# A change to a kernel

A Trainium2 kernel in raw Bass. Each change is traced through the code before it is run; then its result is given, and at the end why.

## The inputs

From the reference program:

~~~python
D_MODEL = 1024
BATCH = 1
SEQ = 128
DEPTH = 2
DEC_BATCH = 1
DEC_SEQ = 256
PAST_LEN = 128
GRID_W = 64
HEAD_DIM = 64
A_HEADS = 6
A_WIDTH = A_HEADS * HEAD_DIM
LORA_W = 64
LORA_A = 64
LORA_G = 128
N_DIR = 2
DECAY_SCALE = 0.606531
B_Q_HEADS = 6
B_KV_HEADS = 2
B_WIDTH = B_Q_HEADS * HEAD_DIM
KV_WIDTH = B_KV_HEADS * HEAD_DIM
ROPE_THETA = 10000.0
Q_BLOCK = 128
POOL_WINDOWS = (2, 4, 8, 16)
C_GROUPS = 4
C_GROUP_W = 64
C_WIDTH = C_GROUPS * C_GROUP_W
MIX_WIDTH = A_WIDTH + B_WIDTH + C_WIDTH
IN_SPLITS = (A_WIDTH, A_WIDTH, A_WIDTH, N_DIR * LORA_W, N_DIR * LORA_A, LORA_G,
             B_WIDTH, KV_WIDTH, KV_WIDTH, C_WIDTH)
IN_COLS = sum(IN_SPLITS)
N_GROUPS = 4
EXP_PER_GROUP = 4
N_EXPERTS = N_GROUPS * EXP_PER_GROUP
TOP_K_INNER = 2
D_EXPERT = 256
ALPHA = (2 * DEPTH) ** 0.25
BETA = (8 * DEPTH) ** -0.25
LN_EPS = 1e-5
GN_EPS = 64e-5
QK_EPS = 1e-6
kernel_name = "hybrid_rwkv7_gqa_pool_hmoe_diffusion_step"
F32 = jnp.float32
~~~

The reference program's inputs, by name, type and shape:

~~~text
x_prompt: float32 [1, 128, 1024]
x_sample: float32 [1, 256, 1024]
state_rwkv: float32 [1, 2, 2, 6, 64, 64]
cache_k: float32 [1, 2, 128, 2, 64]
cache_v: float32 [1, 2, 128, 2, 64]
c: float32 [1, 1024]
c_ctx: float32 [1024]
w_in: float32 [2, 1024, 2432]
w_out: float32 [2, 1024, 1024]
w_mod: float32 [2, 1024, 6144]
b_mod: float32 [2, 6144]
ln1_g: float32 [2, 1024]
ln1_b: float32 [2, 1024]
ln2_g: float32 [2, 1024]
ln2_b: float32 [2, 1024]
rw_w0: float32 [2, 2, 384]
rw_w2: float32 [2, 2, 64, 384]
rw_a0: float32 [2, 2, 384]
rw_a2: float32 [2, 2, 64, 384]
rw_g2: float32 [2, 128, 384]
rw_kk: float32 [2, 384]
rw_ka: float32 [2, 384]
rw_rk: float32 [2, 6, 64]
rw_gn_g: float32 [2, 384]
rw_gn_b: float32 [2, 384]
q_norm: float32 [2, 64]
k_norm: float32 [2, 64]
pool_w: float32 [2, 4, 64, 64]
pool_scale: float32 [2, 256]
rt_grp_w: float32 [2, 1024, 4]
rt_grp_b: float32 [2, 4]
rt_exp_w: float32 [2, 1024, 16]
rt_exp_b: float32 [2, 16]
moe_w1: float32 [2, 16, 1024, 256]
moe_w3: float32 [2, 16, 1024, 256]
moe_w2: float32 [2, 16, 256, 1024]
~~~

## The kernel

This version passes the check below. Parts that the changes do not touch are left out, as marked.

~~~python
from contextlib import ExitStack
import numpy as np
import concourse.bass as bass
from concourse import mybir
ALU = mybir.AluOpType
ACT = mybir.ActivationFunctionType
AX = mybir.AxisListType
F32 = mybir.dt.float32
U8 = mybir.dt.uint8
P = 128
DEPTH = 2
D = 1024
# ... lines 13 to 15 left out
NT = T // P
GRID_W = 64
HD = 64
AH = 6
NJ = AH // 2
# ... lines 21 to 27 left out
DECAY = 0.606531
LN_EPS, GN_EPS, QK_EPS = 1e-5, 64e-5, 1e-6
LEVELS = 7
# ... lines 31 to 41 left out
ORDER = [("mod", 0, i) for i in range(N_MOD)]
# ... lines 43 to 47 left out
PLACE = {item: n for n, item in enumerate(ORDER)}
# ... lines 49 to 52 left out
def item_dmas(item):
    kind, _, i = item
    return 4 if kind == "out" else 7 if kind == "in" and i == 0 else 2
def landed_value(n):
    return sum(16 * item_dmas(ORDER[m]) for m in range(n % RING, n + 1, RING))
def constants():
    f = np.float32
    ident = np.eye(P, dtype=f)
# ... lines 61 to 77 left out
    def band(length):
        out = np.zeros((4, length, length), f)
        tt = np.arange(length)
        for g, w in enumerate(POOL_WINDOWS):
# ... lines 82 to 88 left out
    s, tt = np.arange(P)[:, None], np.arange(P)[None, :]
    strict = np.stack([s < tt, s > tt], 1).astype(f)
    incl = np.stack([s <= tt, s >= tt], 1).astype(f)
    level = np.zeros((P, LEVELS, 3, P), f)
    for k in range(LEVELS):
# ... lines 94 to 98 left out
    mats = np.concatenate([ident, ones_d, head_ones, rot, rope.reshape(P, -1), strict.reshape(P, -1),
                           incl.reshape(P, -1), first.reshape(P, -1), slots], 1)
# ... lines 101 to 103 left out
def build(nc, a, out):
    y_prompt, y_sample, new_state, new_k, new_v = out
    with ExitStack() as ctx:
# ... lines 107 to 110 left out
        bank = [ctx.enter_context(nc.psum_tensor(f"bank{i}", [P, 512], F32)) for i in range(8)]
# ... lines 112 to 117 left out
        ident, ones_d, head_ones, rot = const(P), const(P), const(P), const(P)
        rope_cos, rope_sin = const(DEC), const(DEC)
        strict = const(2 * P).rearrange("p (d n) -> p d n", d=2)
        incl = const(2 * P).rearrange("p (d n) -> p d n", d=2)
        first = const(NT * 4).rearrange("p (t n) -> p t n", t=NT)
        slots = const(P)
        lev = sb("lev", [P, LEVELS, 3, P], U8)
# ... lines 125 to 148 left out
        def view(*shape):
            n = int(np.prod(shape))
            v = region[:, off[0]:off[0] + n]
            off[0] += n
            assert off[0] <= REGION, off[0]
            if len(shape) == 2:
                v = v.rearrange("p (a b) -> p a b", a=shape[0])
            if len(shape) == 3:
                v = v.rearrange("p (a b c) -> p a b c", a=shape[0], b=shape[1])
            return v
        r_t = view(NJ, T)
        kk_t = view(NJ, T)
        v_t = view(NJ, T)
        kd_t = view(2, NJ, T)
        b_t = view(2, NJ, T)
        run = view(2 * NJ * NT, P + 1)
        lo_g = view(T)
        v_tok = view(NT, NJ * P)
        y_t = view(NJ, T)
        centre = view(2 * NJ * NT)
        edge = view(2 * NJ * NT)
        shared = off[0]
        x_m = view(NJ, 4, P)
        xt_m = view(NJ, 4, P)
        at_m = view(NJ, 4, P)
# ... lines 174 to 182 stand in the diff
        s_t = view(NJ, 2, P)
        s_hat = view(NJ, 2, P)
        s_new = view(2, P)
        off[0] = shared
        k_t = view(NJ, T)
        lo_w = view(T)
        lo_a = view(T)
        qk = view(4, T)
        qk_s = view(4, T)
        rs = view(4, T)
        kr = view(NJ, T)
        vp = view(NT, T)
# ... lines 195 to 229 left out
        level = view(LEVELS * 3 * P)
# ... lines 231 to 244 left out
        st_mm, tok_mm, inv_mm, t_mm, x_mm = sem("st_mm"), sem("tok_mm"), sem("inv_mm"), sem("t_mm"), sem("x_mm")
        msc_mm, rhs_mm, sa_mm, ys_mm = sem("msc_mm"), sem("rhs_mm"), sem("sa_mm"), sem("ys_mm")
# ... lines 247 to 255 left out
        pool_cp, poolw_cp = sem("pool_cp"), sem("poolw_cp")
        edge_up, exp_up, st_cp, tok_cp, t_cp = sem("edge_up"), sem("exp_up"), sem("st_cp"), sem("tok_cp"), sem("t_cp")
        rhs_cp, sa_cp, so_cp = sem("rhs_cp"), sem("sa_cp"), sem("so_cp")
        gn_rt, gn_sq, ln_sq, ln_rt = sem("gn_rt"), sem("gn_sq"), sem("ln_sq"), sem("ln_rt")
        modr_cp, modt_cp = sem("modr_cp"), sem("modt_cp")
# ... lines 261 to 268 left out
        scaled_up, at_up, x_up, shat_up = sem("scaled_up"), sem("at_up"), sem("x_up"), sem("shat_up")
        msc_up, ys_up, state_up = sem("msc_up"), sem("ys_up"), sem("state_up")
# ... lines 271 to 273 left out
        x_init = sem("x_init")
        def tiles(s):
            return ((0, 0), (1, 2), (2, 1))[s]
        def tc(t):
            return slice(t * P, (t + 1) * P)
# ... lines 279 to 282 left out
        def quad(ap):
            return ap.rearrange("p (d e) n -> p d e n", d=2)
        def bank4(b):
            return bank[b][:, :].rearrange("p (q n) -> p q n", q=4)
        XL = 2 * NJ * (LEVELS - 2) + NJ
        def xi(l, s, k, j, which):
            base = (l * 3 + s) * XL
            if k < LEVELS - 1:
                return base + (k - 1) * 2 * NJ + 2 * j + which + 1
            return base + (LEVELS - 2) * 2 * NJ + j + 1
        def used(n):
            kind, l, i = ORDER[n]
            if kind == "mod":
                return mod_mm, N_MOD * l + i + 1
            if kind == "in":
                return front_mm, FRONT * l + 3 * (i + 1) + 1
            if kind == "out":
# ... lines 300 to 309 left out
        def _(sp):
            def item(n, first_expert=None):
                kind, l, i = ORDER[n]
# ... lines 313 to 321 left out
                if kind == "mod":
                    halves(w.rearrange("p (c n) -> p c n", c=KT),
                           a["w_mod"][l].rearrange("(c p) n -> p c n", p=P)[:, :, i * 512:(i + 1) * 512])
                elif kind == "in" and i == 0:
# ... lines 326 to 332 left out
                elif kind == "in":
# ... lines 334 to 336 left out
                elif kind == "out":
# ... lines 338 to 348 left out
                else:
                    job, m = divmod(i, JOB_ITEMS)
                    e0 = EPG * job if first_expert is None else first_expert
                    if m < EPG:
                        dst = w.rearrange("p (c n) -> p c n", c=KT)
                        for half, name in enumerate(("moe_w1", "moe_w3")):
                            sp.dma_start(dst[:, :, half * DE:(half + 1) * DE],
# ... lines 356 to 366 left out
            while n < len(ORDER):
                kind, l, i = ORDER[n]
                if kind != "job" or i < OVER * JOB_ITEMS:
# ... lines 370 to 387 left out
        def _(pool):
            pool.dma_start(level, a["level"]).then_inc(level_in, 16)
            for l in range(DEPTH):
# ... lines 391 to 411 left out
                pool.wait_ge(u_up, 2 * KT * l + KT)
                pool.dma_start(bands, a["bands"]).then_inc(bands_in, 16)
                pool.wait_ge(front_cp, FRONT * l + 5)
                pool.dma_start(new_v[0, l].rearrange("t h c -> t (h c)"), vp[:, 0, 0:P]).then_inc(v_out, 16)
                pool.wait_ge(kh_cp, l + 1)
                pool.dma_start(new_k[0, l].rearrange("t h c -> t (h c)"), kh_out).then_inc(k_out, 16)
                for s in range(3):
                    n = l * 3 + s
                    if s == 0:
                        pool.wait_ge(poolw_cp, 2 * (l + 1))
                        pool.wait_ge(bonus_up, NJ * (l + 1))
# ... lines 423 to 431 stand in the diff
                    for e in range(2):
                        dst = new_state[0, l, d].rearrange("(j e) v k -> e v j k", e=2)[e]
                        pool.dma_start(dst, state_out[e * HD:(e + 1) * HD, :, d, e * HD:(e + 1) * HD]).then_inc(s_out, 16)
            for t in range(NT):
                pool.wait_ge(tail_cp, 2 * (t + 1))
                dst = y_prompt[0] if t == 0 else y_sample[0, (t - 1) * P:t * P]
                pool.dma_start(dst, y_out[:, t, :]).then_inc(y_out_s, 16)
            pool.wait_ge(v_out, 16 * DEPTH)
            pool.wait_ge(k_out, 16 * DEPTH)
            pool.wait_ge(s_out, 64 * DEPTH)
            pool.wait_ge(y_out_s, 16 * NT)
        @block.tensor
        def _(pe):
            def item_in(kind, l, i):
                n = PLACE[kind, l, i]
                pe.wait_ge(slot_in[n % RING], landed_value(n))
                return ring[:, n % RING, :]
            def attention(l):
# ... lines 450 to 465 left out
                def turn(i):
# ... lines 467 to 471 left out
                    for c in range(1 if t == 0 else 3):
                        last = pe.transpose(bank[2 + i % 2][:, tc(c)], prob[:, i % 2, tc(c)], ident)
                    last.then_inc(pt_mm, 1)
                def outs(i):
# ... lines 476 to 485 left out
                    for c, vals in enumerate(values):
# ... lines 487 to 497 left out
            def pooling(l):
# ... lines 499 to 503 left out
                        src = slice(P + (2 * c + g) * HD, P + (2 * c + g + 1) * HD)
                        pe.matmul(dst[:, 0:P], vp[:, 0, src], band_p[:, 2 * c + g, :], start=True, stop=True)
                        for k in range(2):
                            last = pe.matmul(dst[:, P:T], vp[:, 1 + k, src], band_s[:, 2 * (2 * c + g) + k, :],
                                             start=(k == 0), stop=(k == 1))
                    last.then_inc(pool_mm, 1)
                for c in range(2):
                    pe.wait_ge(pool_cp, 2 * l + c + 1)
                    for g in range(2):
                        rows_g = slice(g * HD, (g + 1) * HD)
                        last = pe.matmul(bank[6 + c][rows_g, 0:T], pool_w[rows_g, c, :], pool_d[rows_g, c, :],
                                         start=True, stop=True)
# ... lines 516 to 521 stand in the diff
                        for q in range(3):
# ... lines 523 to 538 stand in the diff
                            rows_e = slice(e * HD, (e + 1) * HD)
                            al, be = scaled[rows_e, 1, j, tc(d)], scaled[rows_e, 2, j, tc(d)]
                            lhs, rhs = (al, be) if q < 2 else (be, al)
# ... lines 542 to 547 stand in the diff
                            mod_rows(l + 1, 4 * s + k - 2)
                        if k >= 3:
                            mod_turn(l + 1, 4 * s + k - 3)
                    for j in range(NJ):
                        if k == 1:
                            pe.wait_ge(at_up, NJ * (n + 1))
                        else:
                            pe.wait_ge(x_up, xi(l, s, k - 1, j, 1))
# ... lines 556 to 561 stand in the diff
                            for q in range(4):
                                last = pe.matmul(bank[j][:, tc(q)], xt_m[:, j, q, :], t_m[:, j, q, :], start=True, stop=True)
                            last.then_inc(x_mm, 1)
                        for q in range(4):
                            last = pe.matmul(bank[3 + j][:, tc(q)], t_m[:, j, q, :], xt_m[:, j, q, :], start=True, stop=True)
                        last.then_inc(x_mm, 1)
                if l + 1 < DEPTH:
# ... lines 569 to 574 stand in the diff
                    for m, (kl, kr_) in enumerate(((3, 1), (2, 0), (3, 0))):
                        for d in range(2):
                            for e in range(2):
                                rows_e = slice(e * HD, (e + 1) * HD)
                                last = pe.matmul(bank[2 * (m // 2) + e][:, tc(2 * (m % 2) + d)],
                                                 scaled[rows_e, kl, j, tc(d)], scaled[rows_e, kr_, j, tc(d)],
                                                 start=True, stop=True)
                                if d == 1:
                                    last.then_inc(msc_mm, 1)
                def rhs_of(j):
                    pe.wait_ge(msc_up, 3 * (NJ * n + j) + 1)
                    pe.wait_ge(shat_up, n + 1)
                    if n * NJ + j > 0:
                        pe.wait_ge(rhs_cp, NJ * n + j)
                    for d in range(2):
                        t = tiles(s)[d]
                        pe.matmul(bank[6][:, tc(d)], scaled[:, 1, j, tc(d)], s_hat[:, j, d, :], start=True, stop=False,
# ... lines 592 to 598 stand in the diff
                def solve(j):
                    pe.wait_ge(rhs_cp, NJ * n + j + 1)
                    if n * NJ + j > 0:
                        pe.wait_ge(sa_cp, NJ * n + j)
                    for q in range(4):
                        col = slice(q * HD, (q + 1) * HD)
                        last = pe.matmul(bank[7][:, col], xt_m[:, j, q, :], r_s[:, col], start=True, stop=True)
                    last.then_inc(sa_mm, 1)
                def outputs(j):
                    b = 4 + j % 2
                    pe.wait_ge(sa_cp, NJ * n + j + 1)
                    pe.wait_ge(msc_up, 3 * (NJ * n + j) + 3)
                    if j == 2:
                        pe.wait_ge(ys_up, NJ * n + 1)
                    for d in range(2):
                        t = tiles(s)[d]
                        pe.matmul(bank[b][:, tc(d)], s_hat[:, j, d, :], scaled[:, 0, j, tc(d)], start=True, stop=False,
                                  skip_group_check=True)
# ... lines 617 to 625 stand in the diff
                        last = pe.matmul(dst, tok_m[:, 0, j, tc(d)], sa_s[:, tc(d)], start=False, stop=True,
                                         skip_group_check=True)
# ... lines 628 to 640 stand in the diff
                        for q in range(3):
                            jd = 3 * d2 + q
                            last = pe.transpose(bank[6 + d2][:, tc(q)], s_t[:, jd // 2, jd % 2, :], ident)
                        last.then_inc(so_mm, 1)
            def mod_rows(l, i):
                m = N_MOD * l + i
                w = item_in("mod", l, i).rearrange("p (c n) -> p c n", c=KT)
                if m > 0:
                    pe.wait_ge(modr_cp, m)
                for c in range(KT):
                    for q in range(4):
                        last = pe.matmul(bank[6][CTILE * q:CTILE * (q + 1), 0:P], cond[:, c, :], w[:, c, tc(q)],
                                         start=(c == 0), stop=(c == KT - 1))
                last.then_inc(mod_mm, 1)
            def mod_turn(l, i):
# ... lines 656 to 659 left out
                pe.transpose(bank[7][:, 0:P], mod_row, ident).then_inc(modt_mm, 1)
# ... lines 661 to 668 left out
            for l in range(DEPTH):
                pe.transpose(bank[l][:, 0:n_par(l)], rows[0:n_par(l), l, :],
                             ident[0:n_par(l), 0:n_par(l)]).then_inc(head_mm, 1)
            pe.wait_ge(x_in_s, 16 * NT)
            for t in range(NT):
                for half in range(2):
                    for q in range(4):
                        last = pe.transpose(bank[2 + 2 * t + half][:, tc(q)], x_in[:, t, tc(4 * half + q)], ident)
                    last.then_inc(head_mm, 1)
            for l in range(DEPTH):
# ... lines 679 to 725 left out
                for j in range(NJ):
                    dst = front_bank()
                    for t in range(NT):
                        last = pe.transpose(dst[:, tc(t)], v_tok[:, t, tc(j)], ident)
                    last.then_inc(front_mm, 1)
                pe.wait_ge(front_cp, FRONT * (l + 1))
                pe.transpose(bank[0][:, 0:P], ctx_k[:, :], ident).then_inc(ckt_mm, 1)
                pe.wait_ge(qk_up, l + 1)
                pe.transpose(bank[1][:, 0:P], qk[:, 3, 0:P], ident).then_inc(khead_mm, 1)
# ... lines 735 to 757 left out
                pe.wait_ge(poolw_cp, 2 * (l + 1))
# ... lines 759 to 779 left out
                for g in range(2 * NT):
                    t, half = g // 2, g % 2
                    for q in range(4):
                        last = pe.transpose(bank[g][:, tc(q)], u[:, 4 * half + q, tc(t)], ident)
                    last.then_inc(utok_mm, 1)
                pe.wait_ge(onehot_up, l + 1)
                for t in range(NT + 1):
                    dst = bank[6][:, 4 * t:4 * t + 4]
                    parts = [(strict[:, 0, :], t)] if t < NT else []
                    for before in range(t):
                        parts += [(incl[:, 0, :], before), (strict[:, 1, :], before)]
                    for i, (ones, of) in enumerate(parts):
                        last = pe.matmul(dst, ones, group_1h[:, of, :], start=(i == 0), stop=(i == len(parts) - 1))
                last.then_inc(rank_mm, 1)
                def prepare(job):
# ... lines 795 to 804 left out
                    for t in range(NT):
                        pe.transpose(bank[7][:, tc(t)], sel[:, b, t, :], ident)
# ... lines 807 to 821 left out
                def turn(job, j):
# ... lines 823 to 826 left out
                    for f in range(2):
                        last = pe.transpose(bank[4][:, tc(f)], hs[:, j % 2, tc(f)], ident)
                    last.then_inc(ht_mm, 1)
                def down(job):
                    jn = JOBS * l + job
                    pe.wait_ge(ys_cp, 2 * jn)
                    for pair in range(2):
                        w = item_in("job", l, JOB_ITEMS * job + EPG + pair).rearrange("p (f n) -> p f n", f=4)
                        pe.wait_ge(ht_cp, EPG * jn + 2 * pair + 2)
                        for f in range(4):
                            for half in range(2):
                                last = pe.matmul(bank[5 + half][:, :], hid[:, job % 2, 4 * pair + f, :],
                                                 w[:, f, 512 * half:512 * half + 512],
# ... lines 840 to 882 left out
            for t in range(NT):
                for half in range(2):
                    for q in range(4):
                        last = pe.transpose(bank[2 * t + half][:, tc(q)], h[:, 4 * half + q, tc(t)], ident)
                    last.then_inc(tail_mm, 1)
        @block.scalar
        def _(act):
            def copy(dst, src):
                return act.activation(dst, src, ACT.Copy)
# ... lines 892 to 895 left out
            for s, name in enumerate(("c_ctx", "c")):
# ... lines 897 to 915 left out
            for l in range(DEPTH):
                act.wait_ge(head_mm, l + 1)
                copy(par[:, l, 0:n_par(l)], bank[l][:, 0:n_par(l)]).then_inc(head_cp, 1)
# ... lines 919 to 923 left out
            for g in range(2 * NT):
                t, half = g // 2, g % 2
                act.wait_ge(head_mm, DEPTH + g + 1)
                copy(h[:, 4 * half:4 * half + 4, tc(t)], bank4(2 + g)).then_inc(head_cp, 1)
            act.wait_ge(set_up, 1)
            def mod_rows(l, i):
# ... lines 930 to 932 left out
                copy(mod_row, bank[6][:, 0:P]).then_inc(modr_cp, 1)
            def mod_turned(l, i):
                act.wait_ge(modt_mm, N_MOD * l + i + 1)
                copy(mod_raw[:, 4 * i:4 * i + 4, :],
# ... lines 937 to 940 left out
            def front(l):
# ... lines 942 to 948 left out
                jobs += [(r_t[:, j, :], ACT.Copy) for j in range(NJ)]
# ... lines 950 to 954 left out
                for d in range(2):
                    for j in range(NJ):
                        for dst, col in ((rate, W0), (b_t, A0)):
                            act.activation(dst[:, d, j, :], arrived(n), ACT.Sigmoid,
                                           bias=par[:, l, col + 3 * d + j:col + 3 * d + j + 1]).then_inc(front_cp, 1)
                            n += 1
                for m in range(4):
                    act.activation(rs[:, m, :], arrived(n), ACT.Sqrt, bias=eps[:, 0:1], scale=1.0 / HD).then_inc(front_cp, 1)
# ... lines 963 to 966 left out
                for j in range(NJ):
                    copy(v_t[:, j, :], arrived(n)).then_inc(front_cp, 1)
                    n += 1
            def attention(l):
                def width(i):
                    return P if i < AH else T
                def exps(i):
                    n = 18 * l + i
                    act.wait_ge(max_up, n + 1)
                    if i >= 2:
                        act.wait_ge(pt_mm, n - 1)
                    act.activation(prob[:, i % 2, 0:width(i)], bank[i % 2][:, 0:width(i)], ACT.Exp,
                                   bias=stat[:, 0, i:i + 1], scale=HD ** -0.5,
                                   accum_out=stat[:, 1, i:i + 1]).then_inc(prob_up, 1)
                def turned(i):
# ... lines 982 to 984 left out
                        act.wait_ge(o_mm, n - 1)
                    copy(prob_t[:, i % 2, 0:width(i)], bank[2 + i % 2][:, 0:width(i)]).then_inc(pt_cp, 1)
                def heads(t):
                    act.wait_ge(o_mm, 18 * l + AH * (t + 1))
                    copy(mixed[:, NJ:2 * NJ, tc(t)],
                         bank[4 + t][:, 0:T].rearrange("p (j n) -> p j n", j=NJ)).then_inc(o_cp, 1)
                for i in range(19):
                    if i < 18:
                        exps(i)
                    if i >= 1:
                        turned(i - 1)
# ... lines 996 to 1022 stand in the diff
                            mod_rows(l + 1, 4 * s + k - 2)
                        if k >= 3:
                            mod_turned(l + 1, 4 * s + k - 3)
# ... lines 1026 to 1036 stand in the diff
                    for d2 in range(2):
                        act.wait_ge(so_mm, 2 * l + d2 + 1)
                        copy(state_out[:, :, :, :].rearrange("p j d n -> p (j d) n")[:, 3 * d2:3 * d2 + 3, :],
                             bank4(6 + d2)[:, 0:3, :]).then_inc(so_cp, 1)
            def norm(l, which):
                n = 2 * l + which
                for c in range(KT):
                    act.wait_ge(xc_up, KT * n + c + 1)
                    act.activation(sq[:, c, :], h[:, c, :], ACT.Square).then_inc(ln_sq, 1)
                act.wait_ge(ln_mm, 2 * n + 2)
                act.activation(rstd, bank[5][:, 0:T], ACT.Sqrt, bias=eps[:, 2:3]).then_inc(ln_rt, 1)
            for l in range(DEPTH):
                front(l)
                act.wait_ge(ckt_mm, l + 1)
                copy(ckt, bank[0][:, 0:P]).then_inc(ckt_cp, 1)
                act.wait_ge(khead_mm, l + 1)
                copy(kh_out, bank[1][:, 0:P]).then_inc(kh_cp, 1)
                attention(l)
                for c in range(2):
                    act.wait_ge(pool_mm, 2 * l + c + 1)
                    copy(pool_d[:, c, :], bank[6 + c][:, 0:T]).then_inc(pool_cp, 1)
                for c in range(2):
                    act.wait_ge(poolw_mm, 2 * l + c + 1)
                    act.activation(mixed[:, 2 * NJ + c, :], bank[6 + c][:, 0:T], ACT.Copy,
                                   scale=par[:, l, PSC + c:PSC + c + 1]).then_inc(poolw_cp, 1)
                act.wait_ge(rates_up, l + 1)
                act.activation(edge, centre, ACT.Exp, scale=-DECAY).then_inc(edge_up, 1)
# ... lines 1064 to 1071 left out
                for j in range(NJ):
                    act.wait_ge(gn_mm, 2 * NJ * l + NJ + j + 1)
                    act.activation(gn_r[:, j, :], bank[j][:, 0:T], ACT.Sqrt, bias=eps[:, 1:2],
                                   scale=1.0 / HD).then_inc(gn_rt, 1)
                norm(l, 0)
                for g in range(2 * NT):
                    t, half = g // 2, g % 2
                    act.wait_ge(utok_mm, 2 * NT * l + g + 1)
                    copy(u_tok[:, t, 512 * half:512 * half + 512], bank[g][:, :]).then_inc(utok_cp, 1)
                act.wait_ge(d_up, 2 * l + 1)
                act.activation(g4[1], g4[0], ACT.Exp).then_inc(gexp_up, 1)
                act.wait_ge(d_up, 2 * l + 2)
                act.activation(g1[1], g1[0], ACT.Exp).then_inc(e2_up, 1)
                def prepared(job):
                    jn, b = JOBS * l + job, job % 2
                    for half in range(2):
                        act.wait_ge(xg_mm, 2 * jn + half + 1)
                        copy(xs[:, b, 4 * half:4 * half + 4, :], bank4(2 + half)).then_inc(xg_cp, 1)
                    act.wait_ge(misc_mm, jn + 1)
                    copy(sel_t[:, b, :], bank[7][:, 0:T])
                    copy(gates[:, b, :], bank[7][:, T:T + EPG]).then_inc(misc_cp, 1)
# ... lines 1093 to 1098 left out
                def turned(job, j):
                    act.wait_ge(ht_mm, EPG * (JOBS * l + job) + j + 1)
                    copy(hid[:, job % 2, 2 * j:2 * j + 2, :], bank4(4)[:, 0:2, :]).then_inc(ht_cp, 1)
                def down(job):
                    jn = JOBS * l + job
                    act.wait_ge(down_mm, 2 * jn + 2)
                    for half in range(2):
                        copy(ys[:, 512 * half:512 * half + 512], bank[5 + half][:, :]).then_inc(ys_cp, 1)
# ... lines 1107 to 1129 left out
            for g in range(2 * NT):
                t, half = g // 2, g % 2
                act.wait_ge(tail_mm, g + 1)
                copy(y_out[:, t, 512 * half:512 * half + 512], bank[g][:, :]).then_inc(tail_cp, 1)
        @block.vector
        def _(dve):
            steps = [0]
            def mark(ins):
                steps[0] += 1
                ins.then_inc(vec_step, 1)
                return steps[0]
            def after(n=None):
                dve.wait_ge(vec_step, steps[0] if n is None else n)
            def link(ins):
                mark(ins)
                after()
            tt, ts, stt = dve.tensor_tensor, dve.tensor_scalar, dve.scalar_tensor_tensor
# ... lines 1147 to 1152 left out
            link(dve.tensor_copy(lev[:, :, :, :].rearrange("p a b n -> p (a b n)"), level))
            def modulate(l, which):
                base = 24 * which
                for c in range(KT):
                    for g, (lo, hi) in enumerate(STREAMS):
# ... lines 1158 to 1160 left out
            def residual(l, c, base, psum, done):
                for g, (lo, hi) in enumerate(STREAMS):
                    last = stt(h[:, c, lo:hi], psum[:, lo:hi], mod[:, base + c, g:g + 1], h[:, c, lo:hi],
                               ALU.mult, ALU.add)
                last.then_inc(done, 1)
            def norm(l, which):
# ... lines 1167 to 1175 left out
                for c in range(KT):
                    mark(stt(h[:, c, :], h[:, c, :], par[:, l, g0 + c:g0 + c + 1], rstd, ALU.mult, ALU.mult))
# ... lines 1178 to 1181 left out
            def front(l):
# ... lines 1183 to 1185 left out
                dve.memset(run[:, :, 0:1], 0.0)
                dve.wait_ge(front_cp, base + 19)
                for j in range(NJ):
                    last = ts(kk_t[:, j, :], k_t[:, j, :], par[:, l, KKP + j:KKP + j + 1], None, ALU.mult)
                link(last)
                tt(kr, kk_t, kk_t, ALU.mult).then_inc(kk_sq, 1)
                dve.wait_ge(front_cp, base + 31)
                for d in range(2):
                    for j in range(NJ):
                        for t in range(NT):
                            src = rate[:, d, j, tc(t)]
                            last = dve.tensor_tensor_scan(run[:, 9 * d + 3 * j + t, 1:P + 1], src, src, 0.0,
                                                          ALU.add, ALU.max)
                link(last)
                link(ts(centre, run[:, :, P], 0.5, None, ALU.mult))
                tt(run, run, centre.unsqueeze(2).broadcast_to([P, 2 * NJ * NT, P + 1]), ALU.subtract).then_inc(rates_up, 1)
                for d in range(2):
                    for j in range(NJ):
                        last = ts(kd_t[:, d, j, :], b_t[:, d, j, :], par[:, l, KAP + j:KAP + j + 1],
                                  one_less_ka[:, j:j + 1], ALU.mult, ALU.add)
                link(last)
                for d in range(2):
                    last = tt(kd_t[:, d], kd_t[:, d], k_t, ALU.mult)
# ... lines 1209 to 1211 left out
                for m in range(4):
                    col = QN if m < 3 else KN
                    last = stt(qk[:, m, :], qk[:, m, :], par[:, l, col:col + 1], rs[:, m, :], ALU.mult, ALU.mult)
# ... lines 1215 to 1218 left out
                link(tt(kk_t, kk_t, y_t, ALU.mult))
                for d in range(2):
                    mark(tt(b_t[:, d], b_t[:, d], kk_t, ALU.mult))
                link(tt(kr, kd_t[:, 0], kd_t[:, 1], ALU.add))
                for j in range(NJ):
                    last = stt(kr[:, j, :], r_t[:, j, :], par[:, l, RKP + j:RKP + j + 1], kr[:, j, :], ALU.mult, ALU.mult)
                last.then_inc(bonus_in, 1)
                dve.wait_ge(qk_up, l + 1)
                mark(tt(rs[:, :, P:T], qk[:, :, P:T], rope_cos.unsqueeze(1).broadcast_to([P, 4, DEC]), ALU.mult))
# ... lines 1228 to 1233 left out
            def attention(l):
                def maxima(i):
                    w = P if i < AH else T
                    dve.wait_ge(score_mm, 18 * l + i + 1)
                    link(dve.tensor_reduce(stat[:, 2, i:i + 1], bank[i % 2][:, 0:w], AX.X, ALU.max, negate=True))
                    ts(stat[:, 0, i:i + 1], stat[:, 2, i:i + 1], HD ** -0.5, None, ALU.mult).then_inc(max_up, 1)
                def normal(i):
                    w = P if i < AH else T
                    dve.wait_ge(prob_up, 18 * l + i + 1)
                    link(dve.reciprocal(stat[:, 2, i:i + 1], stat[:, 1, i:i + 1]))
                    ts(prob[:, i % 2, 0:w], prob[:, i % 2, 0:w], stat[:, 2, i:i + 1], None, ALU.mult).then_inc(pn_up, 1)
                for i in range(19):
                    if i < 18:
# ... lines 1247 to 1254 stand in the diff
                    dve.wait_ge(st_cp, 2 * (l + 1))
                dve.wait_ge(edge_up, l + 1)
                for d in range(2):
                    t = tiles(s)[d]
                    for j in range(NJ):
# ... lines 1260 to 1284 stand in the diff
                            dve.wait_ge(x_mm, xi(l, s, k, j, 0))
                            dve.copy_predicated(quad(x_m[:, j]), both(lev[:, k, 0:2, :]), quad(bank4(j))).then_inc(x_up, 1)
# ... lines 1287 to 1296 stand in the diff
                    b = 4 + j % 2
                    dve.wait_ge(ys_mm, NJ * n + j + 1)
                    for d in range(2):
                        t = tiles(s)[d]
                        dst = y_t[:, j, tc(t)]
                        if s == 1 or (s == 0 and d == 0):
                            link(dve.tensor_copy(dst, bank[b][:, tc(d)]))
                        else:
                            link(tt(dst, dst, bank[b][:, tc(d)], ALU.add))
                    for d in range(2):
                        i = 9 * d + 3 * j + tiles(s)[d]
                        last = stt(s_new[:, d, :], bank[b][:, tc(2 + d)], edge[:, i:i + 1], head_ones, ALU.mult, ALU.mult)
                    last.then_inc(ys_up, 1)
                    dve.wait_ge(ys_up, NJ * n + j + 1)
                    for d in range(2):
# ... lines 1312 to 1322 stand in the diff
                    dve.wait_ge(gn_mm, 2 * NJ * l + j + 1)
                    stt(y_t[:, j, :], bank[j][:, 0:T], -1.0 / HD, y_t[:, j, :], ALU.mult, ALU.add).then_inc(gn_c, 1)
                dve.wait_ge(gn_rt, NJ * (l + 1))
                link(dve.reciprocal(gn_r, gn_r))
                link(tt(y_t, y_t, gn_r, ALU.mult))
                for j in range(NJ):
                    last = ts(y_t[:, j, :], y_t[:, j, :], par[:, l, GNG + j:GNG + j + 1], par[:, l, GNB + j:GNB + j + 1],
                              ALU.mult, ALU.add)
                link(last)
                link(tt(y_t, y_t, v_t, ALU.add))
                for j in range(NJ):
                    dve.wait_ge(g_mm, NJ * l + j + 1)
                    tt(mixed[:, j, :], y_t[:, j, :], bank[3 + j][:, 0:T], ALU.mult).then_inc(mixa_up, 1)
            def route(l):
# ... lines 1337 to 1365 left out
                link(stt(gm, oh1, -1e30, ls, ALU.mult, ALU.add))
# ... lines 1367 to 1383 left out
                mark(tt(oh1, oh1, wide(p1), ALU.mult))
# ... lines 1385 to 1390 left out
                link(stt(nb, size, 2 * P + 0.5, nb, ALU.is_gt, ALU.add))
# ... lines 1392 to 1395 left out
                link(stt(more, rank, 2 * P - 0.5, more, ALU.is_gt, ALU.add))
# ... lines 1397 to 1399 left out
                link(stt(code, more, -float(P), rank1, ALU.mult, ALU.add))
                link(ts(ids, first[:, 0, :], -float(EPG), float(EPG * NG), ALU.mult, ALU.add))
                link(dve.tensor_copy(plan_f[:, 0:1], upto[:, 3:4]))
                for over in range(2):
                    link(stt(over_codes[:, :, over], at_over, over + 1.0, code, ALU.is_equal, ALU.mult))
                    link(ts(here, base, over + 0.5, None, ALU.is_lt))
                    link(stt(here, upto, over + 0.5, here, ALU.is_gt, ALU.mult))
# ... lines 1407 to 1418 left out
            def experts(l):
                def hidden(job, j):
# ... lines 1421 to 1426 left out
                    stt(hs[:, j % 2, :], silu[:, j % 2, :], gates[:, job % 2, j:j + 1], bank[j % 2][:, DE:2 * DE],
# ... lines 1428 to 1454 left out
            for l in range(DEPTH):
# ... lines 1456 to 1459 left out
                for which in range(2):
                    lo = 24 * which
                    mark(ts(mod[:, lo + 8:lo + 16, :], mod[:, lo + 8:lo + 16, :], 1.0, None, ALU.add))
                    mark(ts(mod[:, lo + 16:lo + 24, :], mod[:, lo + 16:lo + 24, :], 1.0 / ALPHA, None, ALU.mult))
# ... lines 1464 to 1473 left out
                dve.wait_ge(poolw_cp, 2 * (l + 1))
# ... lines 1475 to 1492 left out
def kernel(**inputs):
# ... lines 1494 to 1498 left out
    aps = {name: nc.dram_tensor(f"in_{name}", v.shape, mybir.dt.from_np(v.dtype), kind="ExternalInput").ap()
           for name, v in arrays.items()}
    outs = [nc.dram_tensor(f"out_{i}", shape, F32, kind="ExternalOutput").ap() for i, shape in enumerate(OUTPUTS)]
# ... lines 1502 to 1504 left out
~~~

## The check

Each version is built for the chip and then run in the instruction-level simulator with its race detector on. The run must end, and the outputs must be finite and agree with the reference within bounds. A version can fail by a data race, a semaphore race, a deadlock, NaN or inf, wrong values, a read of memory that it has not written, or a refusal by the build. The simulator fills memory that was never written with NaN and refuses most reads of bytes that still belong to an earlier tile.

## Change 1, to the kernel above

~~~diff
--- before.py
+++ after.py
@@ -174,9 +174,8 @@
         t_m = view(NJ, 4, P)
         scaled = view(4, NJ, 2 * P)
         tok_m = view(2, NJ, 2 * P)
-        lak = view(4, P)
-        mrb = view(4, P)
-        mrk = view(4, P)
+        lmasks = view(3, 4, P)
+        masks_of = (lmasks, at_m, t_m)
         r_s = view(2 * P)
         sa_s = view(2 * P)
         mod_row = view(P)
@@ -423,9 +422,11 @@
                         pool.wait_ge(v_out, 16 * (l + 1))
                         pool.wait_ge(k_out, 16 * (l + 1))
                     else:
-                        pool.wait_ge(sa_mm, NJ * n)
+                        pool.wait_ge(t_mm, NJ * (LEVELS - 1) * n)
                     for m in (x_m, xt_m):
                         for j in range(NJ):
+                            if s > 0 and m is xt_m:
+                                pool.wait_ge(sa_mm, NJ * (n - 1) + j + 1)
                             pool.tensor_copy(m[:, j], ident.unsqueeze(1).broadcast_to([P, 4, P])).then_inc(x_init, 1)
                 pool.wait_ge(so_cp, 2 * (l + 1))
                 for d in range(2):
@@ -516,6 +517,8 @@
                     last.then_inc(poolw_mm, 1)
             def rwkv_step(l, s):
                 n = l * 3 + s
+                if s == 0:
+                    pe.wait_ge(poolw_cp, 2 * (l + 1))
                 if s == 1:
                     pe.wait_ge(so_cp, 2 * (l + 1))
                     for d2 in range(2):
@@ -523,16 +526,17 @@
                             jd = 3 * d2 + q
                             last = pe.transpose(bank[6 + d2][:, tc(q)], state_nat[:, jd // 2, jd % 2, :], ident)
                         last.then_inc(st_mm, 1)
-                pe.wait_ge(scaled_up, n + 1)
-                for kind in range(2):
-                    for half in range(2):
-                        b = 2 * kind + half
-                        for q in range(4 if half == 0 else 2):
-                            jd = 4 * half + q
-                            last = pe.transpose(bank[b][:, tc(q)], scaled[:, 2 + kind, jd // 2, tc(jd % 2)], ident)
-                        last.then_inc(tok_mm, 1)
-                pe.wait_ge(tok_cp, 4 * (n + 1))
-                for j in range(NJ):
+                def tok(g):
+                    if g >= 2:
+                        pe.wait_ge(tok_cp, 4 * n + g - 1)
+                    for q in range(4 if g % 2 == 0 else 2):
+                        jd = 4 * (g % 2) + q
+                        last = pe.transpose(bank[6 + g % 2][:, tc(q)], scaled[:, 2 + g // 2, jd // 2, tc(jd % 2)], ident)
+                    last.then_inc(tok_mm, 1)
+                pe.wait_ge(scaled_up, 2 * n + 1)
+                for j in range(NJ):
+                    if j == 2 and n > 0:
+                        pe.wait_ge(ys_up, NJ * n)
                     for q in range(4):
                         d = q % 2
                         for e in range(2):
@@ -542,6 +546,10 @@
                             last = pe.matmul(bank[2 * j + e][:, tc(q)], lhs, rhs, start=True, stop=True)
                             if q == 3:
                                 last.then_inc(inv_mm, 1)
+                if s == 1:
+                    pe.wait_ge(st_cp, 2 * (l + 1))
+                tok(0)
+                tok(1)
                 for k in range(1, LEVELS):
                     if l + 1 < DEPTH and k >= 2:
                         if k <= 5:
@@ -556,6 +564,9 @@
                         for q in range(4):
                             last = pe.matmul(bank[j][:, tc(q)], at_m[:, j, q, :], x_m[:, j, q, :], start=True, stop=True)
                         last.then_inc(t_mm, 1)
+                    if k == 1:
+                        tok(2)
+                        tok(3)
                     for j in range(NJ):
                         pe.wait_ge(t_cp, ((l * 3 + s) * (LEVELS - 1) + k - 1) * NJ + j + 1)
                         if k < LEVELS - 1:
@@ -569,6 +580,8 @@
                     pe.wait_ge(modt_cp, N_MOD * (l + 1) + 4 * (s + 1))
                 def masked(j):
                     if j == 0:
+                        pe.wait_ge(tok_cp, 4 * (n + 1))
+                        pe.wait_ge(scaled_up, 2 * n + 2)
                         pe.wait_ge(x_up, xi(l, s, LEVELS - 1, NJ - 1, 1))
                     else:
                         pe.wait_ge(msc_up, 3 * (NJ * n + j))
@@ -592,7 +605,7 @@
                                   skip_group_check=True)
                         for e in range(2):
                             col = slice(d * P + e * HD, d * P + (e + 1) * HD)
-                            last = pe.matmul(bank[6][:, col], lak[:, 2 * d + e, :],
+                            last = pe.matmul(bank[6][:, col], masks_of[j][:, 0, 2 * d + e, :],
                                              v_tok[:, t, j * P + e * HD:j * P + (e + 1) * HD], start=False, stop=True,
                                              skip_group_check=True)
                     last.then_inc(rhs_mm, 1)
@@ -617,9 +630,9 @@
                         for e in range(2):
                             rows_e = slice(e * HD, (e + 1) * HD)
                             pe.matmul(bank[b][rows_e, tc(d)], sa_s[:, d * P + e * HD:d * P + (e + 1) * HD],
-                                      mrb[:, 2 * d + e, :], start=False, stop=False, skip_group_check=True)
+                                      masks_of[j][:, 1, 2 * d + e, :], start=False, stop=False, skip_group_check=True)
                             pe.matmul(bank[b][rows_e, tc(d)], v_tok[:, t, j * P + e * HD:j * P + (e + 1) * HD],
-                                      mrk[:, 2 * d + e, :], start=False, stop=True, skip_group_check=True)
+                                      masks_of[j][:, 2, 2 * d + e, :], start=False, stop=True, skip_group_check=True)
                         dst = bank[b][:, tc(2 + d)]
                         pe.matmul(dst, tok_m[:, 1, j, tc(d)], v_tok[:, t, tc(j)], start=True, stop=False,
                                   skip_group_check=True)
@@ -628,13 +641,14 @@
                     last.then_inc(ys_mm, 1)
                 masked(0)
                 rhs_of(0)
-                for j in range(NJ):
-                    if j + 1 < NJ:
-                        masked(j + 1)
+                masked(1)
+                for j in range(NJ):
                     solve(j)
-                    outputs(j)
+                    if j == 0:
+                        masked(2)
                     if j + 1 < NJ:
                         rhs_of(j + 1)
+                    outputs(j)
                 if s == 0:
                     pe.wait_ge(state_up, NJ * n + NJ)
                     for d2 in range(2):
@@ -996,27 +1010,32 @@
                     if i >= 7 and (i - 7) % AH == 0:
                         heads((i - 7) // AH)
                 heads(2)
+            def exps(s, kinds):
+                for d in range(2):
+                    runs = run[:, 9 * d:9 * d + 9, :].rearrange("p (j t) n -> p j t n", j=NJ)[:, :, tiles(s)[d], :]
+                    for kind in kinds:
+                        with_t, sign = (((1, -1), (0, -1), (1, 1)), ((0, 1), (1, 1), (0, -1)))[d][kind]
+                        act.activation(scaled[:, kind, :, tc(d)], runs[:, :, with_t:with_t + P], ACT.Exp,
+                                       scale=sign * DECAY).then_inc(exp_up, 1)
             def rwkv_step(l, s):
                 n = l * 3 + s
-                if s > 0:
+                if s == 0:
+                    exps(s, (2, 1))
+                else:
                     act.wait_ge(ys_mm, NJ * n)
-                for d, kinds in enumerate((((0, 1, -1), (1, 0, -1), (2, 1, 1)), ((0, 0, 1), (1, 1, 1), (2, 0, -1)))):
-                    t = tiles(s)[d]
-                    runs = run[:, 9 * d:9 * d + 9, :].rearrange("p (j t) n -> p j t n", j=NJ)[:, :, t, :]
-                    for kind, with_t, sign in kinds:
-                        act.activation(scaled[:, kind, :, tc(d)], runs[:, :, with_t:with_t + P], ACT.Exp,
-                                       scale=sign * DECAY).then_inc(exp_up, 1)
+                exps(s, (0,))
                 if s == 1:
                     for d2 in range(2):
                         act.wait_ge(st_mm, 2 * l + d2 + 1)
                         copy(s_t.rearrange("p j d n -> p (j d) n")[:, 3 * d2:3 * d2 + 3, :],
                              bank4(6 + d2)[:, 0:3, :]).then_inc(st_cp, 1)
-                for kind in range(2):
-                    for half in range(2):
-                        w = 4 if half == 0 else 2
-                        act.wait_ge(tok_mm, 4 * n + 2 * kind + half + 1)
-                        copy(tok_m[:, kind].rearrange("p j n -> p (j n)")[:, 512 * half:512 * half + w * P],
-                             bank[2 * kind + half][:, 0:w * P]).then_inc(tok_cp, 1)
+                def tok(g):
+                    w = 4 if g % 2 == 0 else 2
+                    act.wait_ge(tok_mm, 4 * n + g + 1)
+                    copy(tok_m[:, g // 2].rearrange("p j n -> p (j n)")[:, 512 * (g % 2):512 * (g % 2) + w * P],
+                         bank[6 + g % 2][:, 0:w * P]).then_inc(tok_cp, 1)
+                tok(0)
+                tok(1)
                 for k in range(1, LEVELS):
                     if l + 1 < DEPTH and k >= 2:
                         if k <= 5:
@@ -1026,11 +1045,16 @@
                     for j in range(NJ):
                         act.wait_ge(t_mm, (n * (LEVELS - 1) + k - 1) * NJ + j + 1)
                         copy(t_m[:, j], bank4(j)).then_inc(t_cp, 1)
+                    if k == 1:
+                        tok(2)
+                        tok(3)
                 for j in range(NJ):
                     act.wait_ge(rhs_mm, NJ * n + j + 1)
                     copy(r_s, bank[6][:, 0:2 * P]).then_inc(rhs_cp, 1)
                     act.wait_ge(sa_mm, NJ * n + j + 1)
                     copy(sa_s, bank[7][:, 0:2 * P]).then_inc(sa_cp, 1)
+                if s < 2:
+                    exps(s + 1, (2, 1))
                 if s == 0:
                     if l > 0:
                         act.wait_ge(s_out, 64 * l)
@@ -1247,8 +1271,33 @@
                         maxima(i)
                     if i >= 1:
                         normal(i - 1)
+            def scaled_first(l, s):
+                n = l * 3 + s
+                dve.wait_ge(exp_up, 6 * n + 4)
+                for d in range(2):
+                    t = tiles(s)[d]
+                    mark(tt(scaled[:, 3, :, tc(d)], scaled[:, 2, :, tc(d)], kd_t[:, d, :, tc(t)], ALU.mult))
+                    tt(scaled[:, 2, :, tc(d)], scaled[:, 2, :, tc(d)], b_t[:, d, :, tc(t)], ALU.mult)
+                    last = stt(scaled[:, 1, :, tc(d)], kk_t[:, :, tc(t)], -1.0, scaled[:, 1, :, tc(d)], ALU.mult, ALU.mult)
+                last.then_inc(scaled_up, 1)
             def rwkv_step(l, s):
                 n = l * 3 + s
+                if s == 0:
+                    scaled_first(l, s)
+                dve.wait_ge(x_init, 2 * NJ * (n + 1))
+                for j in range(NJ):
+                    for e in range(2):
+                        b = bank4(2 * j + e)
+                        dve.wait_ge(inv_mm, 2 * (NJ * n + j) + e + 1)
+                        dve.copy_predicated(quad(x_m[:, j])[:, :, e, :], lev[:, 0, 0:2, :], b[:, 0:2, :])
+                        tt(quad(at_m[:, j])[:, :, e, :], b[:, 2:4, :], strict, ALU.mult)
+                        last = dve.copy_predicated(quad(xt_m[:, j])[:, :, e, :], lev[:, 0, 1:3, :], b[:, 2:4, :])
+                    last.then_inc(at_up, 1)
+                dve.wait_ge(exp_up, 6 * (n + 1))
+                for d in range(2):
+                    part = scaled[:, 0, :, tc(d)]
+                    last = tt(part, part, r_t[:, :, tc(tiles(s)[d])], ALU.mult)
+                last.then_inc(scaled_up, 1)
                 if s == 0:
                     link(dve.memset(s_t, 0.0))
                 if s == 1:
@@ -1260,25 +1309,6 @@
                         i = 9 * d + 3 * j + t
                         last = ts(s_hat[:, j, d, :], s_t[:, j, d, :], edge[:, i:i + 1], None, ALU.mult)
                 last.then_inc(shat_up, 1)
-                dve.wait_ge(exp_up, 6 * (n + 1))
-                for d in range(2):
-                    t = tiles(s)[d]
-                    def part(kind):
-                        return scaled[:, kind, :, tc(d)]
-                    tt(part(0), part(0), r_t[:, :, tc(t)], ALU.mult)
-                    stt(part(1), kk_t[:, :, tc(t)], -1.0, part(1), ALU.mult, ALU.mult)
-                    mark(tt(part(3), part(2), kd_t[:, d, :, tc(t)], ALU.mult))
-                    last = tt(part(2), part(2), b_t[:, d, :, tc(t)], ALU.mult)
-                last.then_inc(scaled_up, 1)
-                dve.wait_ge(x_init, 2 * NJ * (n + 1))
-                for j in range(NJ):
-                    for e in range(2):
-                        b = bank4(2 * j + e)
-                        dve.wait_ge(inv_mm, 2 * (NJ * n + j) + e + 1)
-                        dve.copy_predicated(quad(x_m[:, j])[:, :, e, :], lev[:, 0, 0:2, :], b[:, 0:2, :])
-                        tt(quad(at_m[:, j])[:, :, e, :], b[:, 2:4, :], strict, ALU.mult)
-                        last = dve.copy_predicated(quad(xt_m[:, j])[:, :, e, :], lev[:, 0, 1:3, :], b[:, 2:4, :])
-                    last.then_inc(at_up, 1)
                 for k in range(1, LEVELS):
                     for j in range(NJ):
                         if k < LEVELS - 1:
@@ -1287,10 +1317,10 @@
                         dve.wait_ge(x_mm, xi(l, s, k, j, 1))
                         dve.copy_predicated(quad(xt_m[:, j]), both(lev[:, k, 1:3, :]), quad(bank4(3 + j))).then_inc(x_up, 1)
                 def masks(j):
-                    for m, (dst, mask) in enumerate(((lak, strict), (mrb, incl), (mrk, incl))):
+                    for m, mask in enumerate((strict, incl, incl)):
                         for e in range(2):
                             dve.wait_ge(msc_mm, 6 * (NJ * n + j) + 2 * max(m, 1) + e + 1)
-                            last = tt(quad(dst)[:, :, e, :], bank4(2 * (m // 2) + e)[:, 2 * (m % 2):2 * (m % 2) + 2, :],
+                            last = tt(quad(masks_of[j][:, m])[:, :, e, :], bank4(2 * (m // 2) + e)[:, 2 * (m % 2):2 * (m % 2) + 2, :],
                                       mask, ALU.mult)
                         last.then_inc(msc_up, 1)
                 def outputs(j):
@@ -1312,11 +1342,12 @@
                         i = 9 * d + 3 * j + tiles(s)[d]
                         last = stt(s_t[:, j, d, :], s_hat[:, j, d, :], edge[:, i:i + 1], s_new[:, d, :], ALU.mult, ALU.add)
                     last.then_inc(state_up, 1)
-                masks(0)
-                for j in range(NJ):
+                for j in range(NJ):
+                    masks(j)
+                for j in range(NJ):
+                    if j == NJ - 1 and s < 2:
+                        scaled_first(l, s + 1)
                     outputs(j)
-                    if j + 1 < NJ:
-                        masks(j + 1)
                 dve.wait_ge(state_up, NJ * (n + 1))
             def heads_norm(l):
                 for j in range(NJ):
~~~

### Trace

1. The hunks, in order.
- Views: `lak`, `mrb`, `mrk` (12P columns) become `lmasks = view(3, 4, P)` of equal size. `masks_of` adds `at_m` and `t_m` as mask buffers.
- Pool: `x_m` init waits `t_mm`. `xt_m` init waits `sa_mm` per j.
- PE head of `rwkv_step`: a `poolw_cp` wait at s = 0. The token transposes become `tok(g)` on banks 6 and 7 instead of 0..3. `scaled_up` counts two per step. A `ys_up` wait comes before j = 2.
- PE: `st_cp` wait at s = 1, then `tok(0)`, `tok(1)`. `tok(2)`, `tok(3)` sit between the t and x matmuls of k = 1.
- PE tail: `masked(0)` waits `tok_cp` and `scaled_up`. Masks are read through `masks_of[j]`. The solve/outputs order changes.
- ACT: `exps` is split by kind, with kinds 2 and 1 of step s+1 issued early. `tok(g)` copies from banks 6 and 7, in two places.
- DVE: `scaled_first` is split off, the inverse masks come earlier, kind 0 later, and all `masks` run before the outputs.

2. Does the `exp_up` / `scaled_up` arithmetic agree? At n = 0, ACT issues `exps(0, (2, 1))`, 2 × 2 = 4 increments, then `exps(0, (0,))`, 2 more. DVE waits 6n+4 = 4, then 6. At the end of s = 0, ACT issues 4 more, giving 10, and `scaled_first(l, 1)` waits 6·1+4 = 10. At n = 2 nothing is issued early for s = 3, and n = 3 starts with its own 4. `scaled_up` reaches 2n+1 after `scaled_first` and 2n+2 after kind 0, all from DVE. The counts agree.

3. Can early exps of kinds 2 and 1 overwrite operands still being read? ACT gets there after `act.wait_ge(sa_mm, NJ * n + 3)`. PE has by then issued `masked(0..2)` and `rhs_of(0..2)`, the readers of kinds 1, 2 and 3, before `solve(2)`. The Trainium skill's TensorE page says matmuls start and complete in program order, so `sa_mm` covers them. Kind 0 is still read by `outputs(2)`, but it is rewritten only after `act.wait_ge(ys_mm, NJ * n)`. Closed.

4. Are `at_m` and `t_m` free as mask buffers? `masks(1)` writes `at_m` after DVE's last wait on `x_mm` at k = 6. PE's k = 6 `t_mm` readers of `at_m` are earlier, and its `x_mm` readers of `t_m` are covered by the j = 2 wait. The next `at_m` write waits `inv_mm` of the next step, issued after `outputs(2)`. The next `t_m` write by ACT waits the next `t_mm`. Shapes: `masks_of[1][:, m]` is (P, 4, P), which `quad` accepts, and `masks_of[1][:, 0, 2 * d + e, :]` is [P, P]. Closed.

5. The Pool init: `x_m` is read last by the k = 6 `t_mm`; `NJ * (LEVELS - 1) * n` = 18n covers all earlier steps. `xt_m` of j is read last in `solve(j)`, counted by `sa_mm` NJ(n-1)+j+1. Both close.

6. Is there a cycle? PE j = 0: `solve(0)`, `masked(2)` (needs `msc_up` ≥ 3(NJn+2), that is `masks(1)`), `rhs_of(1)`, `outputs(0)`. DVE finishes all three masks before its first `outputs`, and `masks(2)` needs `masked(2)`, which depends on no DVE output. DVE's `scaled_first(l, s + 1)` waits for ACT after `sa_cp` of j = 2. PE `solve(2)` needs `rhs_cp` only from ACT, and `outputs(1)` uses bank 5 without `ys_up`. No cycle.

7. Banks 0..5: `inv_mm` for j = 2 writes banks 4 and 5 after `ys_up` ≥ NJn, so DVE has read the old outputs. Banks 0..3 hold masks read before `msc_up` 3(NJn+j)+3, which PE waited in `outputs(2)`. Closed.

8. Banks 6 and 7 on entry to `tok(0)`, `tok(1)`: at s = 0 the `poolw_cp` wait covers pooling. At s = 1 `so_cp` and then `st_cp` cover the state transposes. For the preceding solve, `outputs` waits `sa_cp`, and `solve` waits `rhs_cp`. Closed. `tok(2)` waits `tok_cp` ≥ 4n+1 and `tok(3)` ≥ 4n+2, so the two rounds do not collide.

9. Who next writes banks 6 and 7 after `tok(2)`, `tok(3)`? With l = 0, `l + 1 < DEPTH` holds, and k = 2 begins on PE with `mod_rows(l + 1, 4 * s + k - 2)`. Its body writes `bank[6][CTILE * q:CTILE * (q + 1), 0:P]`. Its waits are `slot_in` in `item_in` and `pe.wait_ge(modr_cp, m)`. Is either ordered after ACT's copy of `tok(2)` from bank 6?

10. Run l = 0, s = 0. ACT in k = 1 issues three `t_m` copies (`t_cp` 1, 2, 3), then `tok(2)`: `act.wait_ge(tok_mm, 3)` and a copy of `bank[6][:, 0:512]` giving `tok_cp` 3, then `tok(3)` giving 4. PE in k = 1 issues the t matmuls, `tok(2)` after `tok_cp` ≥ 1, `tok(3)` after `tok_cp` ≥ 2, then waits `t_cp` 1, 2, 3 and issues the x matmuls. All three `t_cp` increments come before the `tok(2)` copy on ACT, so they say nothing about it.

11. At k = 2 PE runs `mod_rows(1, 0)`, m = N_MOD. The value N_MOD of `modr_cp` is reached by the copies of all earlier mod items, those of layer 0. The copy for item m itself raises it to N_MOD + 1, and ACT does that one after `tok(3)`. So the wait can already hold. `slot_in` is a DMA arrival on a ring slot, not tied to the `tok(2)` copy. The `x_up` wait of k = 2 stands after the `mod_rows` call, and leads back through DVE to PE's matmuls and ACT's `t_cp`, still not to `tok_cp` 3.

12. The first wait on `tok_cp` ≥ 4(n+1) is in `masked(0)`, after all levels. Hence PE's matmul write to bank 6, columns 0:128, and ACT's read of bank 6, columns 0:512, are unordered. The PSUM page of the Trainium skill states that a TensorE write and a ScalarE access to one bank and quadrant at once is a collision, and that the data read may be wrong. The earlier layout put the tokens in banks 0..3, away from this.

13. Bank 7 is different: `mod_turn` at k = 3 follows ACT's copy of `mod_row`, which comes after `tok(3)`. The lines at the top of `mod_turn` are left out, so whether it waits `modr_cp` is not seen; the finding does not need it.

14. Forecast: counts, buffers and the wait graph hold. The fault is the unordered PE write into bank 6 by `mod_rows` at k = 2 against ACT's `tok(2)` copy, met in the first step of layer 0. No printed wait orders the two on any schedule, so a race detector should report a data race before any wrong value shows.

Verdict before the run: it fails with a data race (chance of passing: 4 in 100).

### Result

The version failed with a data race.

~~~text
PsumBankConflict: PSUM bank conflict (core 0): PE WRITE(bank6) and the earlier Activation READ(bank6) both use PSUM bank 6, partitions 0-31, and nothing orders them: the earlier instruction is Activation instruction #162 and engine PE is only synchronized with Activation instructions through #161.
Prior Instruction I-7606 : ACT Activation wait:S[tok_mm]>=3 out=[dt.float32@region_set+23094:[[28300, 128], [1, 512]]] in=[dt.float32@bank6_set:[[512, 128], [1, 512]], 0, 1, 0] func=ActivationFunctionType.Copy  update:S[tok_cp]++1
Current Instruction I-1817 :  PE Matmult wait:S[modr_cp]>=12 out=[dt.float32@bank6_set:[[512, 32], [1, 128]]] in=[dt.float32@ring_set:[[12288, 128], [1, 128]], dt.float32@cond_set:[[256, 128], [1, 32]]] start_tensor_calc=True stop_tensor_calc=False tile_size=(128, 32) tile_position=(0, 0) 
~~~

## Trying a fix

Steps 9 to 12 found this fault. Activation instruction I-7606 is the `tok(2)` copy, waiting `tok_mm` >= 3; PE instruction I-1817 is the `mod_rows` write at k = 2, waiting `modr_cp` >= 12. The repair must make PE wait for `tok_cp`; the full count also covers bank 7.

~~~diff
--- before.py
+++ after.py
@@ -554,4 +554,5 @@
                     if l + 1 < DEPTH and k >= 2:
                         if k <= 5:
+                            pe.wait_ge(tok_cp, 4 * (n + 1))
                             mod_rows(l + 1, 4 * s + k - 2)
                         if k >= 3:
~~~

ACT raises `tok_cp` to 4(n+1) only after both k = 1 copies, so `mod_rows` on bank 6 and the later `mod_turn` on bank 7 follow them. No cycle arises: those copies need `t_mm` and `tok_mm` increments that PE issued before k = 2. In layer 1 no mod work runs, and `masked(0)` already waits. Space and counts stay unchanged. The remaining risk is a second fault in the reordered steps, hidden by the early stop. Chance of passing: 86 in 100.

The patched version passed the check.

The pass confirms that ordering `mod_rows` after `tok(2)` clears the conflict, and no second fault appeared; the patched version was not run on a chip. The patch cures the fault and keeps every part of the change. It gives up the overlap of the k = 2 `mod_rows` with the `tok(3)` copy, since 4n+3 would cover bank 6. The repeated waits at k = 3 to 5 are already met. The text before the run said that the repair must wait for `tok_cp`; any order from the `tok(2)` copy to the first PE write into bank 6 would do, and `tok_cp` is the counter that this copy itself raises.

## Why change 1 failed

The deciding rule is that a PE write and an ACT read of one bank and quadrant must be ordered; the message states it, and so does the PSUM page of the Trainium skill.

Before the change the tokens used banks 0 to 3, and PE waited `tok_cp` for all four copies before the inverse matmuls.

By that page a collision raises an error and colliding reads mostly return wrong data.

On a chip. The run could end with that error and wrong token values when the two overlap; this was not run.

The trace in hindsight. The forecast of the trace was right, by the right cause. Steps 9 to 12 decided it, and they hold.

Step 6 leaves out that `solve(2)` also waits `sa_cp` for j = 1; ACT raises that before its j = 2 copy into `r_s`, so there is still no cycle.

Step 13 left bank 7 open on left-out lines, but printed code closes it. At k = 3 `mod_rows` runs before `mod_turn`, and its `modr_cp` wait needs ACT's `mod_row` copy of the k = 2 item, which ACT issues after `tok(3)`. The wait of the patched version on the full count is therefore more than bank 7 needed.

The pass of the patched version in the simulator supports steps 2 to 8, which the first run stopped too early to test in full.

To carry over. When a transfer is moved to a PSUM bank that interleaved work also uses, check that the next writer's first write to that bank is ordered after the moved read. A wait on the reader's own counter gives that order, and so does a wait on a count reached only after the read, directly or through a chain of waits. A count that instructions before the read can already reach does not.
